# A change to a kernel

A Trainium2 kernel in raw Bass. Each change is traced through the code before it is run; then its result is given, and at the end why.

## The inputs

From the reference program:

~~~python
D_MODEL = 1024
BATCH = 1
SEQ = 256
DEPTH = 2
CHUNK = 64
Q_BLOCK = 128
PLE_DIM = 256
MLA_HEADS = 4
MLA_NOPE = 64
MLA_ROPE = 32
MLA_V = 64
MLA_Q_RANK = 192
MLA_KV_RANK = 128
ROPE_THETA = 10000.0
DIFF_HEADS = 4
DIFF_QK = 64
DIFF_V = 2 * DIFF_QK
SB_HEADS = 4
SB_D = 64
REL_BUCKETS = 32
REL_MAX_DIST = 128
N_EXPERTS = 16
N_GROUPS = 4
EXPERTS_PER_GROUP = N_EXPERTS // N_GROUPS
TOP_K = 2
D_EXPERT = 512
MLA_IN = MLA_Q_RANK + MLA_KV_RANK + MLA_ROPE
DIFF_IN = 2 * DIFF_HEADS * 2 * DIFF_QK + DIFF_HEADS * DIFF_V
SB_IN = 3 * SB_HEADS * SB_D
D_IN = MLA_IN + DIFF_IN + SB_IN
D_MIX = MLA_HEADS * MLA_V + DIFF_HEADS * DIFF_V + SB_HEADS * SB_D
DEEPNORM_ALPHA = (2 * DEPTH) ** 0.25
DEEPNORM_BETA = (8 * DEPTH) ** -0.25
EPS = 1e-5
NEG_INF = -1e30
GLA_HEADS = 4
GLA_DK = 128
GLA_DV = 128
GLA_QK = GLA_HEADS * GLA_DK
GLA_V = GLA_HEADS * GLA_DV
GLA_GATE_RANK = 16
GLA_GATE_NORM = 16.0
GLA_CHUNK = 64
GMLP_GROUPS = 4
GMLP_GROUP_CH = 128
GMLP_CHUNK = 128
MOBA_HEADS = 4
def setup_inputs(seed=0):
    out = dict(first_inputs(seed))
    for name, value in second_inputs(seed + 1).items():
        if name != "x":
            out[name + "_2"] = value
    return out
def setup_inputs(seed=0):
    import zlib
    import numpy as np
    out = dict(_drawn_inputs(seed))
    spreads = {}
    factors = {'mla_q_norm': 8.0,
     'mla_kv_norm': 4.767,
     'w_gate_up_2': 2.763,
     'b_gate_2': 7.772,
     'gla_norm_w_2': 27.333,
     'gmlp_ln_g_2': 51.629,
     'gmlp_ln_b_2': 48.596,
     'gmlp_b_s_2': 2.992}
    for name, (base, spread) in spreads.items():
        noise = np.random.default_rng([zlib.crc32(name.encode()), seed]).standard_normal(out[name].shape)
        drawn = base * np.exp(spread * noise) if base else spread * noise
        out[name] = __import__('jax').numpy.asarray(drawn.astype(out[name].dtype))
    for name, factor in factors.items():
        out[name] = (out[name] * factor).astype(out[name].dtype)
    return out
~~~

## The kernel

This version passes the check below. Parts that the changes do not touch are left out, as marked.

~~~python
from contextlib import ExitStack
import numpy as np
import concourse.mybir as mybir
F32 = mybir.dt.float32
F32R = mybir.dt.float32r
I32 = mybir.dt.int32
ALU = mybir.AluOpType
ACT = mybir.ActivationFunctionType
AX = mybir.AxisListType
P = 128
SLOTS = P // 2
GROUP = 4
S = 256
NT = S // P
D = 1024
KD = D // P
DEPTH = 2
# ... lines 18 to 33 left out
C_IDENT, C_TRI, C_ONES, C_SBKEEP, C_SBNEG, C_CAUSAL, C_CHUNK, C_SCAN, C_COL, C_RANK, C_SWAP, C_IOTA, C_FOLD = (
    0, 128, 256, 384, 512, 640, 768, 832, 1088, 1096, 1112, 1144, 1272)
N_CONST = 1272 + SLOTS
COL_INV1, COL_INV2, COL_SIGN, COL_NHALF, COL_PART, COL_STEP = range(6)
def constants():
# ... lines 39 to 56 left out
    c[:, C_COL + COL_NHALF] = -0.5
# ... lines 58 to 72 left out
def bcast_mid(ap, n):
    return ap.unsqueeze(1).to_broadcast([ap.shape[0], n, ap.shape[1]])
def bcast_last(ap, n):
    return ap.unsqueeze(2).to_broadcast([ap.shape[0], ap.shape[1], n])
def weight_plan(a):
# ... lines 78 to 90 left out
    for l in range(DEPTH):
# ... lines 92 to 99 left out
        for i in (1, 2, 3, 0):
            rows(f"w_o {i}", a["w_o"][l], 256 * i)
# ... lines 102 to 148 left out
    def mark(self, name, *label, by=1):
        self.count[name] = self.count.get(name, 0) + by
        if label:
            self.value[name, label] = self.count[name]
        return self.sem(name), by
# ... lines 154 to 157 left out
    def at(self, name, *label):
        return self.sem(name), self.value[name, label] if self.counted else 1
    def now(self, name):
        return self.sem(name), self.count.get(name, 0)
class Banks:
    def __init__(self, signals):
        self.signals, self.first = signals, {}
# ... lines 165 to 167 left out
    def hold(self, pe, label, banks, by):
        for sig, old in sorted({f for b in banks for f in self.former[b]}):
            pe.wait_ge(*self.signals.at(sig, old))
        for b in banks:
            self.former[b] = tuple((sig, label) for sig in by.split())
        self.first[label] = banks[0]
        return banks[0]
    def take(self, pe, label, by, n=1, among=8):
# ... lines 176 to 179 left out
        return self.hold(pe, label, list(range(b, b + n)), by)
    def wait_free(self, pe, bank):
        for sig, label in sorted({f for f in self.former[bank] if f}):
            pe.wait_ge(*self.signals.at(sig, label))
    def of(self, label):
        return self.first.get(label, 0)
# ... lines 186 to 193 left out
def build(nc, a, out):
    with ExitStack() as ctx:
        def sb(name, shape, dt=F32):
            return ctx.enter_context(nc.sbuf_tensor(name, shape, dt))
        sig = Signals(lambda name: ctx.enter_context(nc.semaphore(name)))
        banks = Banks(sig)
        UNIT = 2048
        NRAW, NSPLIT = 3, 3
# ... lines 202 to 210 left out
        small = sb("small", [P, 256])
        ARENA = 13568
        arena = sb("arena", [P, ARENA])
        opa = (sb("opa_hi", [P, KD, S], F32R), sb("opa_lo", [P, KD, S], F32R))
# ... lines 215 to 223 left out
        lam = sb("lam", [P, DEPTH, 4])
        rb_row = sb("rb_row", [P, 16])
        flags = sb("second_pass_flags", [P, DEPTH], I32)
        PS = ctx.enter_context(nc.psum_tensor("PS", [P, 8, 512], F32))
        ident = const[:, C_IDENT:C_IDENT + P]
        tri, ones = const[:, C_TRI:C_TRI + P], const[:, C_ONES:C_ONES + P]
        before = const[:, C_SBKEEP:C_SBKEEP + P]
# ... lines 231 to 233 left out
        col = lambda i: const[:, C_COL + i:C_COL + i + 1]
        cos1, sin1, cos2, sin2 = (rope_tab[:, i, :] for i in range(4))
        def mem(start, n):
            assert start + n <= ARENA
            return arena[:, start:start + n]
# ... lines 239 to 251 left out
        def places():
            last, found, nth = [None] * (NRAW + 3), [], 0
            for u, (name, *_) in enumerate(plan):
# ... lines 255 to 257 left out
                place = min(allowed, key=lambda i: -1 if last[i] is None else last[i])
# ... lines 259 to 284 left out
        def load_unit(sp, u):
            if u.former is not None:
                sp.wait_ge(*sig.at("w_lo", u.former, 1))
            if u.raw >= NRAW:
                l = int(u.name[-1])
                sp.wait_ge(*(sig.at("ps", f"mla y {l}"), sig.at("norm_dve", f"ln1 {l} new1"),
# ... lines 291 to 299 left out
        def split_vector(dve, u):
            for i, (c, e) in enumerate(u.halves):
                dve.wait_ge(*sig.at("w_hi", u.u, i))
                dve.tensor_tensor(u.flat[1][:, c:e], u.x[:, c:e], u.flat[0][:, c:e].bitcast(F32),
                                  ALU.subtract).then_inc(*sig.mark("w_lo", u.u, i))
# ... lines 305 to 330 left out
        def transpose(pe, o, i):
            n = i.shape[0]
            return pe.transpose(o, i, const[0:n, C_IDENT:C_IDENT + n])
        def project_T(pe, names, x, by, KC=KD, among=8, between=None, norm=None):
            for name in names:
                u = use(pe, name)
                b = banks.take(pe, name, by, among=among)
                for j in range(u.n // P):
                    if j and between is not None:
# ... lines 340 to 358 left out
        def project_rows(pe, label, names, n, x, by, among=8, at=None, between=None):
            b = [banks.hold(pe, f"{label} t{t}", (at[t],), by) if at else banks.take(pe, f"{label} t{t}", by, among=among)
                 for t in range(NT)]
            k0 = 0
            for name in names:
                if k0 and between is not None:
# ... lines 365 to 369 left out
                        last = rows_still(pe, PS[:, b[t], 0:n], u, at_k(x, kk, t * P, (t + 1) * P), at_k(u.pair, k, 0, n),
                                          kk == 0, kk == KD - 1, t == k == 0)
                    if t == 0 and name == names[-1]:
                        last.then_inc(*sig.mark("ps", f"{label} t0"))
# ... lines 374 to 380 stand in the diff
            groups = [(n,) for n in names[:-2]] + [names[-2:]] if turns else [(n,) for n in names]
# ... lines 382 to 387 stand in the diff
                        if t == 0:
                            use(pe, name)
                            if i < len(ready):
                                pe.wait_ge(*ready[i])
                        sp = final and name == names[-1]
                        for half in range(2):
                            for k in range(u.k):
                                last = rows_still(pe, PS[:, 4 + 2 * t + half, :], u,
                                                  at_k(x, kk + k, t * P, (t + 1) * P),
                                                  at_k(u.pair, k, 512 * half, 512 * half + 512), not begun and k == 0,
                                                  sp and k == u.k - 1, t == half == k == 0)
                        kk += u.k
                        if t == NT - 1:
                            last.then_inc(*sig.mark("ps", name))
                        elif sp:
                            last.then_inc(*sig.mark("ps", f"{label} t0"))
                k_of, begun = kk, True
            if final:
                sig.also("ps", f"{label} t1")
# ... lines 407 to 425 left out
        def turn_tile(pe, label, t):
            for half in range(2):
                pe.wait_ge(*sig.at("norm_dve", f"{label} new{t}{half}"))
                b = banks.hold(pe, f"{label} T{t}{half}", (4 + 2 * t + half,), "dve_took")
# ... lines 430 to 433 left out
        def rows_to_T(pe, label, first=0):
            for t in range(NT):
                keep_clock(pe, banks.turn % 4, 8 if t else first)
                turn_tile(pe, label, t)
        def turn_probs(pe, label, source, pairs, ok):
            pe.wait_ge(*ok)
            for i, b in enumerate(pairs):
                banks.hold(pe, f"{label} turn{i}", (b, b + 1), "dve_took" if i else "act_took")
# ... lines 442 to 445 left out
        def values_T(pe, o, v, w, hd):
            pe.matmul(o[:, 0:S], v[:, 0, hd, :], w[:, hd, 0:S], start=True, stop=False)
            return pe.matmul(o[:, P:S], v[:, 1, hd, :], w[:, hd, S:384], start=False, stop=True)
# ... lines 449 to 453 left out
        def scores(pe, label, t, kq, at=None):
            n, nb = seg(t)[1], 1 if t == 0 else 2
            b = banks.take(pe, label, "act_took", n=nb) if at is None else banks.hold(
# ... lines 457 to 461 left out
        def project_takes(e, feed, names, who, put):
            for i, name in enumerate(names):
                feed(name)
                if put is not None:
                    e.wait_ge(*sig.at("ps", name))
                    put(PS[:, banks.of(name), :].rearrange("p (j s) -> p j s", j=2), 2 * i).then_inc(*sig.mark(who, name))
        def rows_takes(e, feed, label, names, who, put):
            feed(*names)
            if put is not None:
# ... lines 471 to 475 left out
        def lo_part(dve, lo, view, hi):
            return dve.tensor_tensor(lo, view, hi.bitcast(F32), ALU.subtract)
# ... lines 478 to 489 left out
        unread, unread2 = mem(8192, D), mem(6144, 512)
        gained = mem(6144, NT * D).rearrange("p (t d) -> p t d", t=NT)
        stat = [small[:, 8 * t:8 * t + 8] for t in range(NT)]
        def norm_vector(dve, label, scale, turned=True):
            for t in range(NT):
                dve.wait_ge(*sig.at("ps", f"{label} t{t}"))
                dve.scalar_tensor_tensor(h[:, t, :], h[:, t, :], scale, acc(t), ALU.mult, ALU.add,
                                         accum_out=stat[t][:, 0:1]).then_inc(*sig.mark("dve_took", f"{label} t{t}"))
# ... lines 498 to 507 left out
                dve.wait_ge(*sig.at("junk_act", f"{label} squares{t}"))
# ... lines 509 to 518 left out
        def norm_squares(act, label, t):
            act.wait_ge(*sig.now("junk_act"))
            act.wait_ge(*sig.at("norm_dve", f"{label} mean{t}"))
            act.activation(unread[:, :], h[:, t, :], ACT.Square, bias=stat[t][:, 1:2],
                           accum_out=stat[t][:, 2:3]).then_inc(*sig.mark("junk_act", f"{label} squares{t}"))
        def norm_scalar(act, label, turned=True):
# ... lines 525 to 527 left out
                    turned_hi(act, label, t)
        def norm_gpsimd(pool, label):
            for t in range(NT):
                pool.wait_ge(*sig.at("norm_dve", f"{label} var{t}"))
# ... lines 532 to 540 stand in the diff
            dve.wait_ge(*sig.at("ps", label))
            fix(view).then_inc(*sig.mark(chain))
            dve.wait_ge(*sig.now(chain))
            dve.tensor_reduce(st[:, 0:4], view, AX.X, ALU.max, negate=True).then_inc(*sig.mark(chain))
            dve.wait_ge(*sig.now(chain))
            dve.tensor_scalar(st[:, 0:4], st[:, 0:4], scale, None, ALU.mult).then_inc(*sig.mark(chain, f"{label} max"))
        def softmax_scalar(act, label, t, scale, st, dst, chain):
            view = score_view(banks.of(label), t)
            act.wait_ge(*sig.at(chain, f"{label} max"))
            for hd in range(4):
                last = act.activation(dst[:, hd, :], view[:, hd, :], ACT.Exp, bias=st[:, hd:hd + 1], scale=scale,
                                      accum_out=st[:, 4 + hd:5 + hd])
            last.then_inc(*sig.mark("act_took", label))
        def softmax_scale(dve, label, st, dst, n, chain):
# ... lines 555 to 557 left out
            dve.tensor_tensor(dst, dst, bcast_last(st[:, 8:12], n), ALU.mult).then_inc(*sig.mark(chain, f"{label} probs"))
        def turn_takes(e, label, b, i, dst, put):
            e.wait_ge(*sig.at("ps", f"{label} turn{i}"))
            return put(dst[:, 2 * i:2 * i + 2, :], PS[:, b:b + 2, 0:384])
        def step(e, chain, ins, *label):
            ins.then_inc(*sig.mark(chain, *label))
            e.wait_ge(*sig.now(chain))
# ... lines 565 to 570 left out
        ang, turns, red = mem(2048, 256), mem(2304, 256), (mem(2560, 256), mem(2816, 256))
        posq = small[:, 184:248].rearrange("p (t q) -> p t q", t=NT)
# ... lines 573 to 591 left out
        def small_sync(sp):
            for dst, src in ((b1cols[:, :, 0], a["mla_q_norm"][:, 0:P]), (b1cols[0:64, :, 1], a["mla_q_norm"][:, P:Q_RANK]),
                             (b1cols[:, :, 2], a["mla_kv_norm"]), (b1cols[:, :, 3], a["diff_subln"]),
                             (b2cols[:, :, 4], a["gla_norm_w_2"])):
                sp.dma_start(dst, src.rearrange("l p -> p l")).then_inc(*sig.landing("small_in"))
# ... lines 597 to 602 left out
        def tables_scalar(act):
            def sines(blk):
                for part in range(2):
                    act.wait_ge(*sig.at("tab_dve", f"angle {blk}{part}"))
                    act.activation(rope_tab[:, 2 * blk + part, :], red[part], ACT.Sin,
                                   scale=col(COL_SIGN) if part else 1.0).then_inc(*sig.mark("tab_act", f"rope {blk}"))
# ... lines 609 to 627 left out
            for l in range(DEPTH):
                act.wait_ge(*sig.at("tab_dve", f"lambda sums {l}"))
                act.activation(lam[:, l, 0:2], lam[:, l, 0:2], ACT.Exp).then_inc(*sig.mark("tab_act", f"lambda {l}"))
        def tables_vector(dve):
            c = "tab_dve"
            def angles(blk):
                if blk:
                    dve.wait_ge(*sig.at("tab_act", f"rope {blk - 1}"))
                step(dve, c, dve.tensor_scalar(ang, posf[:, blk, :], col(COL_INV1 + blk), None, ALU.mult))
                for part in range(2):
                    r = red[part]
                    step(dve, c, dve.tensor_scalar(turns, ang, 1.0 / TWO_PI, 0.25 * (1 - part), ALU.mult, ALU.add))
                    step(dve, c, dve.tensor_scalar(turns, turns, MAGIC, None, ALU.add))
                    step(dve, c, dve.tensor_scalar(turns, turns, MAGIC, None, ALU.subtract))
                    step(dve, c, dve.scalar_tensor_tensor(r, turns, -PI1, ang, ALU.mult, ALU.add))
                    step(dve, c, dve.scalar_tensor_tensor(r, turns, -PI2, r, ALU.mult, ALU.add))
                    step(dve, c, dve.scalar_tensor_tensor(r, turns, -PI3, r, ALU.mult, ALU.add))
# ... lines 645 to 652 left out
            step(dve, c, dve.tensor_tensor(relb[:, 0, :], relb[:, 0, :], relb[:, 1, :], ALU.subtract))
            step(dve, c, dve.tensor_scalar(relb[:, 0, :], relb[:, 0, :], 8.0, None, ALU.mult))
            step(dve, c, dve.tensor_copy(steps_s[0][:, :], relb[:, 0, :]))
            dve.tensor_tensor(steps_s[1][:, :], relb[:, 0, :], steps_s[0][:, :].bitcast(F32), ALU.subtract).then_inc(
# ... lines 657 to 659 left out
            for i in range(16):
# ... lines 661 to 664 left out
                for t, k0, n in ((0, 0, P), (1, P, S)):
                    dve.scalar_tensor_tensor(past[i % 2][:, :, k0:k0 + n], bcast_mid(posk[:, 0:n], 2), col(COL_STEP),
                                             bcast_last(posq[:, t, 2 * i:2 * i + 2], n), ALU.subtract, ALU.is_ge).then_inc(
# ... lines 668 to 670 left out
            for l in range(DEPTH):
                for j in range(2):
                    v = lam_in[:, 2 * j, l, :]
                    step(dve, c, dve.tensor_tensor(v, v, lam_in[:, 2 * j + 1, l, :], ALU.mult))
                    dve.tensor_reduce(lam[:, l, j:j + 1], v, AX.X, ALU.add).then_inc(*sig.mark(c, f"lambda sums {l}"))
# ... lines 676 to 681 left out
            for l in range(DEPTH):
                dve.wait_ge(*sig.at("tab_act", f"lambda {l}"))
                step(dve, c, dve.tensor_tensor(lam[:, l, 2:3], lam[:, l, 0:1], lam[:, l, 1:2], ALU.subtract))
                lam_init = 0.8 - 0.6 * float(np.exp(-0.3 * l))
                dve.tensor_scalar(lam[:, l, 3:4], lam[:, l, 2:3], lam_init, None, ALU.add).then_inc(*sig.mark(c, "lambdas"))
# ... lines 687 to 717 left out
        mv = mem(12800, 512).rearrange("p (t h d) -> p t h d", t=NT, h=4)
# ... lines 719 to 725 left out
        M1, MT = T3, T2
# ... lines 727 to 730 left out
        sneg = bcast_mid(const[:, C_SBNEG:C_SBNEG + P], 4)
        ms = small[:, 16:32]
        st_mla = [small[:, 112 + 12 * t:124 + 12 * t] for t in range(NT)]
        st_diff = [[small[:, 32 + 24 * m + 12 * t:44 + 24 * m + 12 * t] for t in range(NT)] for m in range(2)]
        so1 = small[:, 80:112]
# ... lines 736 to 739 left out
        def half_rows(b, hd):
            return PS[64 * (hd % 2):64 * (hd % 2) + 64, b, (hd // 2) * S:(hd // 2 + 1) * S]
        def tensor_block1(pe, tables, l):
# ... lines 743 to 745 left out
            project_T(pe, L("diff q0"), hT, "act_took")
# ... lines 747 to 775 left out
            for taken in ("diff q0", "diff q1", "diff k0", "diff k1"):
# ... lines 777 to 791 left out
            pe.wait_ge(*sig.at("mla_pool", n_("up weights")))
            pe.wait_ge(*sig.at("act_took", n_("crow T1")))
            b = banks.hold(pe, n_("mla v"), (1,), "act_took")
# ... lines 795 to 798 left out
            b = banks.hold(pe, n_("mla k"), (2,), "act_took")
# ... lines 800 to 803 left out
            b = banks.hold(pe, n_("mla qv"), (4, 5), "act_took dve_took")
# ... lines 805 to 812 left out
            for i, b in ((0, 0), (1, 4)):
                banks.hold(pe, n_(f"sb z{i}"), (b, b + 1), "act_took")
                for j in range(2):
                    hd = 2 * i + j
                    pe.matmul(PS[:, b + j, 0:S], sb_k(hd)[:, 0:P], sb_q(hd), start=True, stop=True)
                    last = pe.matmul(PS[:, b + j, S:384], sb_k(hd)[:, P:S], sb_q(hd)[:, P:S], start=True, stop=True)
                last.then_inc(*sig.mark("ps", n_(f"sb z{i}")))
# ... lines 820 to 827 stand in the diff
                    last = pe.matmul(o, AT[:, hd, t * P:(t + 1) * P], dv[:, 0, hd, :], start=True, stop=t == 0)
                    if t == 1:
                        last = pe.matmul(o, AT[:, hd, S:384], dv[:, 1, hd, :], start=False, stop=True)
                last.then_inc(*sig.mark("ps", n_(f"diff o{t}")))
            banks.hold(pe, n_("sb later"), (4, 5, 6, 7), "dve_took")
            pe.wait_ge(*sig.at("sb_dve", n_("softplus")))
            for hd in range(4):
# ... lines 835 to 841 stand in the diff
                scores(pe, n_(f"mla s{t}"), t, lambda hd, t, n: (qf[0:96, hd, t * P:(t + 1) * P], kf[0:96, hd, 0:n]),
# ... lines 843 to 849 stand in the diff
            pe.wait_ge(*sig.at("sb_act", n_("weights")))
            b = banks.hold(pe, n_("sb y"), (3,), "act_took dve_took")
            for hd in range(4):
                last = values_T(pe, half_rows(b, hd), sv, z, hd)
            last.then_inc(*sig.mark("ps", n_("sb y")))
            pe.wait_ge(*sig.at("diff_dve", n_("y lo 1")))
# ... lines 856 to 868 stand in the diff
            u = use(pe, n_("ple proj"))
            banks.turn = 1
            for half in range(2):
                for t in range(NT):
# ... lines 873 to 877 left out
                if half == 0:
                    turn_tile(pe, n_("ln1"), 0)
            sig.also("ps", n_("ple proj"))
        def scalar_block1(act, feed, tables, l):
# ... lines 882 to 884 left out
            into = lambda dst: lambda view, c: copy(dst[:, c:c + 2, :], view)
            project_takes(act, feed, L("diff q0"), "act_took", into(dqT))
            project_takes(act, feed, L("diff q1"), "act_took", into(dqT[:, 2:4, :]))
            for name, dst in (("diff k0", dkT), ("diff k1", dkT[:, 2:4, :])):
# ... lines 889 to 892 left out
                into(dst)(PS[:, banks.of(n_(name)), :].rearrange("p (j s) -> p j s", j=2), 0).then_inc(
# ... lines 894 to 904 left out
            for t in range(NT):
                squares(act, crow[:, t, 0:Q_RANK], ms[:, 2 * t:2 * t + 1])
                squares(act, crow[:, t, Q_RANK:], ms[:, 2 * t + 1:2 * t + 2], n_("mla squares"))
# ... lines 908 to 915 left out
            def diff_exp(t, m):
                k0, n = seg(t)
                softmax_scalar(act, n_(f"diff s{t}{m}"), t, 0.125, st_diff[m][t], (A1, A2)[m][:, :, k0:k0 + n], "diff_dve")
# ... lines 919 to 929 left out
            for t in range(NT):
                act.wait_ge(*sig.at("ps", n_(f"crow T{t}")))
                b, s = banks.of(n_(f"crow T{t}")), slice(t * P, (t + 1) * P)
                act.activation(cqT[:, 0, s], PS[:, b, 0:P], ACT.Copy, scale=g[:, 0:1])
                act.activation(cqT[0:64, 1, s], PS[0:64, b, P:2 * P], ACT.Copy, scale=g[0:64, 1:2])
                act.activation(ckvT[:, s], PS[:, b, 2 * P:3 * P], ACT.Copy, scale=g[:, 2:3]).then_inc(
# ... lines 936 to 939 left out
            copy(mv.rearrange("p t h d -> p (t h d)"), PS[:, banks.of(n_("mla v")), :]).then_inc(
# ... lines 941 to 948 left out
            turn_takes(act, n_("diff"), 6, 0, AT, copy).then_inc(*sig.mark("act_took", n_("diff") + " turn0"))
            for i in range(2):
                act.wait_ge(*sig.at("ps", n_(f"sb z{i}")))
                b = banks.of(n_(f"sb z{i}"))
                act.activation(z[:, 2 * i:2 * i + 2, :], PS[:, b:b + 2, 0:384], ACT.Copy, scale=0.125).then_inc(
                    *sig.mark("act_took", n_(f"sb z{i}")))
            feed(n_("diff v0"))
            act.wait_ge(*sig.at("sb_dve", n_("minus size")))
            step(act, "sb_act", act.activation(ex, ex, ACT.Exp, scale=-1.0))
# ... lines 958 to 985 stand in the diff
            turn_takes(act, n_("mla"), 0, 0, MT, copy).then_inc(*sig.mark("act_took", n_("mla") + " turn0"))
            feed(n_("w_o 3"))
            act.wait_ge(*sig.at("ps", n_("mla y")))
            hi_part(act, opa[0][:, 0:2, :], one_bank(banks.of(n_("mla y")), 2)).then_inc(*sig.mark("act_took", n_("mla y")))
            feed(n_("w_o 0"))
            norm_squares(act, n_("ln1"), 0)
            for half in range(2):
# ... lines 993 to 996 left out
                if half == 0:
                    turned_hi(act, n_("ln1"), 0)
                    norm_squares(act, n_("ln1"), 1)
            turned_hi(act, n_("ln1"), 1)
            feed(n_("ple proj"))
        def vector_block1(dve, feed, tables, l):
# ... lines 1003 to 1005 left out
            feed(n_("diff q0"))
# ... lines 1007 to 1023 left out
            step(dve, "dve_took", dve.tensor_tensor(kr2, PS[64:96, banks.of(n_("kr swap")), 0:S], sin1[64:96, :], ALU.mult),
                 n_("kr swap"))
            dve.wait_ge(*sig.now(c))
            dve.tensor_tensor(kf[64:96, :, :], bcast_mid(kr, 4), bcast_mid(kr2, 4), ALU.add).then_inc(*sig.mark(c, n_("k rope")))
            dve.wait_ge(*sig.at("junk_act", n_("mla squares")))
# ... lines 1029 to 1042 left out
            def diff_max(t, m):
                k0, n = seg(t)
                softmax_vector(dve, n_(f"diff s{t}{m}"), t, 0.125, st_diff[m][t],
                               lambda v: dve.tensor_tensor(v, v, bias8[:, :, k0:k0 + n], ALU.add), c)
            def diff_probs(t):
                k0, n = seg(t)
                s1, s2 = A1[:, :, k0:k0 + n], A2[:, :, k0:k0 + n]
# ... lines 1050 to 1058 stand in the diff
            diff_max(0, 1)
            feed(n_("sb q"))
            diff_max(1, 0)
            diff_max(1, 1)
# ... lines 1063 to 1074 left out
            qv = two_banks(banks.of(n_("mla qv")))
            dve.wait_ge(*sig.at(c, n_("k rope")))
            dve.tensor_tensor(qr, qv[64:96, :, :], bcast_mid(cos1[64:96, :], 4), ALU.mult).then_inc(*sig.mark(c))
            step(dve, "dve_took", dve.tensor_tensor(qr2, qv[96:128, :, :], bcast_mid(sin1[96:128, :], 4), ALU.mult), n_("mla qv"))
# ... lines 1079 to 1096 stand in the diff
            def mla_max(t):
                k0, n = seg(t)
                softmax_vector(dve, n_(f"mla s{t}"), t, float((64 + 32) ** -0.5), st_mla[t], lambda v: dve.tensor_tensor(
                    v[0:64, :, n - 64:n], v[0:64, :, n - 64:n], bcast_mid(chunk_mask, 4), ALU.add), "mla_dve")
# ... lines 1101 to 1121 stand in the diff
                *sig.mark("dve_took", n_("sb y")))
            mla_probs(1)
            feed(n_("w_o 2"))
            turn_takes(dve, n_("mla"), 2, 1, MT, copy).then_inc(*sig.mark("dve_took", n_("mla") + " turn1"))
            dve.wait_ge(*sig.at("ple_act", n_("p hi")))
            lo_part(dve, opb[1][:, 0:2, :], pT, opb[0][:, 0:2, :]).then_inc(*sig.mark("ple_dve", n_("p")))
            feed(n_("w_o 3"))
            dve.wait_ge(*sig.at("act_took", n_("mla y")))
            lo_part(dve, opa[1][:, 0:2, :], one_bank(banks.of(n_("mla y")), 2), opa[0][:, 0:2, :]).then_inc(
                *sig.mark("dve_took", n_("mla y")))
            feed(n_("w_o 0"))
            if l == 0:
                dve.wait_ge(*sig.at("small_in", "all"))
            norm_vector(dve, n_("ln1"), ALPHA)
            feed(n_("ple proj"))
        def gpsimd_block1(pool, l):
# ... lines 1138 to 1146 left out
            pool.tensor_copy(su_vn, su_kv[:, :, 64:128]).then_inc(*sig.mark("mla_pool", n_("up weights")))
# ... lines 1148 to 1150 left out
            rstd(pool, so1[:, 16:24], so1[:, 8:16]).then_inc(*sig.mark("diff_pool", n_("rstd")))
            norm_gpsimd(pool, n_("ln1"))
# ... lines 1153 to 1162 left out
        most = small[:, 136:137]
        flat2 = lambda v: v[:, :, :].rearrange("p k s -> p (k s)")
        h_split = tuple(flat2(v).rearrange("p (t k f) -> p t k f", t=NT, k=KD) for v in opa)
# ... lines 1166 to 1170 left out
        gate_of = lambda group: small[:, 138 + GROUP * (group % 2):138 + GROUP * (group % 2) + GROUP]
# ... lines 1172 to 1174 left out
        def tensor_experts(pe, l):
# ... lines 1176 to 1178 left out
            def first_gate(t):
                for k in range(KD):
                    if k % 4 == 0:
                        pe.wait_ge(*sig.at("dve_took", n_("ln1") + f" T{t}{k // 4}"))
# ... lines 1183 to 1186 left out
            turn_tile(pe, n_("ln1"), 1)
            pe.wait_ge(*sig.at("dve_took", n_("ln1") + " T11"))
# ... lines 1189 to 1200 left out
            project_tiles(pe, (n_("ple gate 1"), n_("ple gate 2")), hT, "act_took", among=4)
# ... lines 1202 to 1208 left out
            project_tiles(pe, (n_("ple gate 3"),), hT, "act_took", among=4)
# ... lines 1210 to 1299 left out
            for t in range(NT):
                banks.hold(pe, n_("ln2") + f" t{t}", (4 + 2 * t, 5 + 2 * t), "dve_took")
# ... lines 1302 to 1315 left out
            sig.also("ps", n_("ln2") + " t1")
            pe.wait_ge(*sig.at("route_dve", n_("flag")))
        def scalar_experts(act, feed, l):
# ... lines 1319 to 1362 left out
            def down(e_):
                feed(n_(f"down {e_} 0"), n_(f"down {e_} 1"))
                act.wait_ge(*sig.at("dve_took", n_(f"pick gate {e_ // GROUP}")))
                for half in range(2):
# ... lines 1367 to 1370 left out
                    act.activation(y_e[0][:, half, :], PS[:, banks.of(name), :], ACT.Copy,
                                   scale=gate_of(e_ // GROUP)[:, e_ % GROUP:e_ % GROUP + 1]).then_inc(*sig.mark("moe_act", name))
# ... lines 1373 to 1385 left out
        def route_vector(dve, l):
# ... lines 1387 to 1403 left out
            step(dve, "dve_took", dve.tensor_copy(sc, PS[:, banks.of(n_("router T")), 0:32].rearrange("p (t e) -> p t e", t=NT)),
                 n_("router T"))
# ... lines 1406 to 1413 left out
            step(dve, c, dve.tensor_tensor(s4, s4, bcast_last(i8, 4), ALU.mult))
            step(dve, c, dve.tensor_scalar(i8, i8, 1.0, -NEG, ALU.subtract, ALU.mult))
            step(dve, c, dve.tensor_tensor(s4, s4, bcast_last(i8, 4), ALU.add))
# ... lines 1417 to 1436 left out
            dve.tensor_reduce(most, PS[:, b, 32:48], AX.X, ALU.max).then_inc(*sig.mark("dve_took", n_("counts")))
# ... lines 1438 to 1441 left out
        def vector_experts(dve, feed, l):
# ... lines 1443 to 1464 left out
            dve.tensor_copy(gT[:, :], PS[0:16, banks.of(n_("slot T")), 0:S]).then_inc(*sig.mark("dve_took", n_("slot T")))
# ... lines 1466 to 1477 left out
                    dve.tensor_copy(picked_to(k), picked_from(name)).then_inc(*sig.mark("dve_took", name))
                name = n_(f"pick gate {group}")
                dve.wait_ge(*sig.at("ps", name))
                dve.tensor_copy(gate_of(group), PS[:, banks.of(name), 0:GROUP]).then_inc(*sig.mark("dve_took", name))
# ... lines 1482 to 1484 left out
                dve.tensor_tensor(hidT, sil, PS[:, banks.of(name), 256:512], ALU.mult).then_inc(*sig.mark("dve_took", name))
# ... lines 1486 to 1488 left out
            def down(e_):
                feed(n_(f"down {e_} 0"), n_(f"down {e_} 1"))
                for half in range(2):
                    name = n_(f"down {e_} half {half}")
                    dve.wait_ge(*sig.at("moe_act", name))
                    dve.scalar_tensor_tensor(y_e[1][:, half, :], PS[:, banks.of(name), :],
                                             gate_of(e_ // GROUP)[:, e_ % GROUP:e_ % GROUP + 1], y_e[0][:, half, :].bitcast(F32),
                                             ALU.mult, ALU.subtract).then_inc(*sig.mark("dve_took", name))
# ... lines 1497 to 1508 left out
        def gpsimd_experts(pool, l):
# ... lines 1510 to 1517 left out
            def hot_rows(e_):
                pool.tensor_scalar(from_slot, slot_b[:, e_, :], col(COL_PART), None, ALU.is_equal).then_inc(
# ... lines 1520 to 1538 left out
        def tensor_again(pe, l):
            c, v = f"again{l}_pe", f"again{l}_dve"
            pe.wait_ge(*sig.at(v, "ready"))
# ... lines 1542 to 1578 left out
        def vector_again(dve, l):
# ... lines 1580 to 1583 left out
            step(dve, c, dve.scalar_tensor_tensor(gate, slot, float(SLOTS), gate, ALU.is_ge, ALU.mult), "ready")
# ... lines 1585 to 1596 left out
        def sync_again(sp, l):
            for e_ in range(N_EXP):
                sp.wait_ge(*(sig.at(f"again{l}_pe", f"down {e_ - 1}") if e_ else sig.at(f"again{l}_dve", "ready")))
# ... lines 1600 to 1629 left out
        so2 = small[:, 136:168]
        sz = [small[:, 168 + 8 * t:176 + 8 * t] for t in range(NT)]
        st_mix = [small[:, 112 + 12 * t:124 + 12 * t] for t in range(NT)]
# ... lines 1633 to 1637 left out
        def tensor_block2(pe, l):
            L = lambda *names: tuple(f"{n} {l}" for n in names)
            n_ = lambda name: f"{name} {l}"
            project_tiles(pe, L("gla v0"), hT, "act_took", among=4, norm="ln2 1" if l == 0 else "ln2b 0")
            project_tiles(pe, L("gla v1"), hT, "act_took")
            project_T(pe, L("gla q0", "gla q1"), hT, "act_took")
# ... lines 1644 to 1695 left out
            project_rows(pe, n_("gmlp v"), L("gmlp v0", "gmlp v1"), 512, hT, "act_took", between=lambda: gla_rows(0))
            gla_rows(1)
            project_T(pe, L("mix q0", "mix q1"), hT, "act_took")
# ... lines 1699 to 1704 left out
            def swap(dst, w):
                pe.wait_ge(*sig.at("act_took", n_(f"mix {w}1")))
                b = banks.take(pe, n_(f"mix {w} swap"), "dve_took", n=2)
                for j in range(2):
                    last = pe.matmul(two_banks(b)[0:32, 2 * j:2 * j + 2, :], swap32, dst[0:32, 2 * j:2 * j + 2, :], start=True,
# ... lines 1710 to 1734 left out
            pe.wait_ge(*sig.at("act_took", n_("mix") + " turn0"))
            pe.wait_ge(*sig.at("dve_took", n_("mix") + " turn1"))
# ... lines 1737 to 1755 left out
        def scalar_block2(act, feed, l):
# ... lines 1757 to 1787 left out
            act.activation(ebp, ebp, ACT.Ln, bias=1.0).then_inc(*sig.mark(c, n_("log")))
            feed(n_("gla g0"))
            act.wait_ge(*sig.at("gla_dve", n_("decay to end")))
            act.activation(ebp, ebn, ACT.Exp, scale=1.0 / 16).then_inc(*sig.mark(c, n_("decay")))
            act.activation(la, la, ACT.Exp, scale=1.0 / 16).then_inc(*sig.mark(c, n_("to end")))
            act.activation(ebn, ebn, ACT.Exp, scale=-1.0 / 16).then_inc(*sig.mark(c, n_("growth")))
# ... lines 1794 to 1845 left out
            turn_takes(act, n_("mix"), 4, 0, MTT, copy).then_inc(*sig.mark("act_took", n_("mix") + " turn0"))
# ... lines 1847 to 1851 left out
            for i in range(2):
                act.wait_ge(*sig.at("merge_dve", n_(f"merged 2 {i}2")))
                hi_part(act, opa[0][:, 4 * i:4 * i + 4, :], mT[:, 4 * i:4 * i + 4, :]).then_inc(
# ... lines 1855 to 1858 left out
            for i in range(N_STAGE + 1):
                if i < N_STAGE:
# ... lines 1861 to 1870 left out
                    hi_part(act, opa[0][:, q:q + 2, :], relu2[i % 2]).then_inc(*sig.mark("ff_act", n_(f"up {i}")))
# ... lines 1872 to 1875 left out
        def vector_block2(dve, feed, l):
# ... lines 1877 to 1893 left out
            dve.wait_ge(*sig.at("gla_act", n_("log")))
# ... lines 1895 to 1899 left out
            dve.tensor_tensor(la16, bc16[:, :, 63:64].to_broadcast([P, 16, 64]), bc16, ALU.subtract).then_inc(
# ... lines 1901 to 1927 left out
            for t in range(NT):
# ... lines 1929 to 1932 left out
                dve.tensor_scalar(v, v, s6[:, 1:2], None, ALU.subtract).then_inc(*sig.mark(c, n_(f"centred {t}")))
            dve.wait_ge(*sig.at("junk_act", n_("gla squares")))
# ... lines 1935 to 1939 left out
            dve.tensor_tensor(o8, o8, bcast_last(so2[:, 16:24], P), ALU.mult).then_inc(*sig.mark("gla_dve", n_("rows")))
            for t in range(NT):
                s6 = sz[t]
                dve.wait_ge(*sig.at("junk_act", n_(f"gmlp squares {t}")))
# ... lines 1944 to 1965 left out
                step(dve, "dve_took", dve.tensor_tensor(tmpr[0:32, :, :], two_banks(banks.of(n_(f"mix {w} swap")))[0:32, :, :],
                                                        sin, ALU.mult), n_(f"mix {w} swap"))
# ... lines 1968 to 1980 left out
                dve.tensor_tensor(zT[:, :, s], vs[:, :, s], sg_bs, ALU.add).then_inc(*sig.mark("dve_took", n_("gmlp vs")))
# ... lines 1982 to 2003 left out
                            dve.tensor_tensor(m, view, s, ALU.mult).then_inc(*sig.mark("dve_took", name))
                        else:
                            step(dve, "dve_took", dve.tensor_tensor(s, view, s, ALU.mult), name)
                            dve.wait_ge(*sig.now("merge_dve"))
                            dve.tensor_tensor(m, m, s, ALU.add).then_inc(*sig.mark("merge_dve", n_(f"merged {i} {half}{c}")))
            def split_merged(i):
                dve.wait_ge(*sig.at("merge_act", n_(f"split {i}")))
                lo_part(dve, opa[1][:, 4 * i:4 * i + 4, :], mT[:, 4 * i:4 * i + 4, :], opa[0][:, 4 * i:4 * i + 4, :]).then_inc(
# ... lines 2012 to 2015 left out
            turn_takes(dve, n_("mix"), 6, 1, MTT, dve.tensor_copy).then_inc(*sig.mark("dve_took", n_("mix") + " turn1"))
# ... lines 2017 to 2026 left out
            for i in range(N_STAGE + 1):
                if i < N_STAGE:
# ... lines 2029 to 2034 left out
                    lo_part(dve, opa[1][:, q:q + 2, :], relu2[i % 2], opa[0][:, q:q + 2, :]).then_inc(
# ... lines 2036 to 2063 left out
        def param(sp, label, *pairs):
            for dst, src in pairs:
                sp.dma_start(dst, src).then_inc(*sig.landing("params_in", label))
# ... lines 2067 to 2074 left out
        def before_unit(sp, name, l):
# ... lines 2076 to 2081 left out
            if name == "w_o 0":
                sp.wait_ge(*sig.at("ps", f"mla qv {l}"))
                sp.wait_ge(*sig.at("mla_pool", f"up weights {l}"))
                norm_params(sp, f"ln1 {l}", a["ln1_g"][l], a["ln1_b"][l])
                sp.wait_ge(*sig.at("ps", f"mla s1 {l}"))
# ... lines 2087 to 2108 left out
        def sync_program(sp):
            x_in(sp)
            first, ends = NRAW, [place["diff q0 1"] + NRAW, place["gla v0 0"] + NRAW]
# ... lines 2112 to 2115 left out
            for l, end in enumerate(ends):
# ... lines 2117 to 2119 left out
                first = end
# ... lines 2121 to 2211 left out
        sig.restart(counted=True)
# ... lines 2213 to 2237 left out
~~~

## The check

Each version is built for the chip and then run in the instruction-level simulator with its race detector on. The run must end, and the outputs must be finite and agree with the reference within bounds. A version can fail by a data race, a semaphore race, a deadlock, NaN or inf, wrong values, a read of memory that it has not written, or a refusal by the build. The simulator fills memory that was never written with NaN and refuses most reads of bytes that still belong to an earlier tile.

## Change 1, to the kernel above

~~~diff
--- before.py
+++ after.py
@@ -374,7 +374,7 @@
                 last.then_inc(*sig.mark("ps", name))
                 k0 += u.k
             sig.also("ps", f"{label} t1")
-        def accumulate_rows(pe, names, x, k_of, label, first, final, ready=(), turns=False):
+        def accumulate_rows(pe, names, x, k_of, label, first, final, ready=(), turns=False, midway=None):
             if first:
                 for t in range(NT):
                     banks.hold(pe, f"{label} t{t}", (4 + 2 * t, 5 + 2 * t), "dve_took")
@@ -382,6 +382,8 @@
             begun = not first
             for group in groups:
                 for t in range(NT):
+                    if t and midway is not None:
+                        midway()
                     kk = k_of
                     for i, name in enumerate(group):
                         u = units[place[name]]
@@ -532,9 +534,9 @@
                 rstd(pool, stat[t][:, 4:5], stat[t][:, 3:4]).then_inc(*sig.mark("norm_pool", f"{label} rstd{t}"))
         def rstd(pool, dst, var):
             return pool.tensor_tensor(dst, var, col(COL_NHALF).to_broadcast([P, var.shape[1]]), ALU.pow)
-        def squares(act, src, total, *label, dst=None):
+        def squares(act, src, total, *label, dst=None, scale=1.0):
             act.wait_ge(*sig.now("junk_act"))
-            act.activation((unread if dst is None else dst)[:, 0:src.shape[1]], src, ACT.Square, accum_out=total).then_inc(
+            act.activation((unread if dst is None else dst)[:, 0:src.shape[1]], src, ACT.Square, scale=scale, accum_out=total).then_inc(
                 *sig.mark("junk_act", *label))
         def softmax_vector(dve, label, t, scale, st, fix, chain):
             view = score_view(banks.of(label), t)
@@ -820,8 +822,8 @@
             project_rows(pe, n_("diff v"), L("diff v0", "diff v1"), 512, hT, "act_took", at=(6, 7))
             pe.wait_ge(*sig.at("act_took", n_("diff") + " turn0"))
             pe.wait_ge(*sig.at("dve_took", n_("diff") + " turn1"))
-            pe.wait_ge(*sig.at("act_took", n_("diff v") + " t1"))
-            for t in range(NT):
+            for t in range(NT):
+                pe.wait_ge(*sig.at("act_took", n_("diff v") + f" t{t}"))
                 b = banks.hold(pe, n_(f"diff o{t}"), (2 + t,), "act_took")
                 for hd in range(4):
                     o = one_bank(b, 4)[:, hd, :]
@@ -835,7 +837,8 @@
                 pe.matmul(PS[:, 4 + hd, 0:S], tri, sp_[:, hd, 0:S], start=True, stop=False)
                 pe.matmul(PS[:, 4 + hd, P:S], ones, sp_[:, hd, S:384], start=False, stop=True)
                 last = pe.matmul(PS[:, 4 + hd, S:384], tri, sp_[:, hd, S:384], start=True, stop=True)
-            last.then_inc(*sig.mark("ps", n_("sb later")))
+                if hd % 2:
+                    last.then_inc(*sig.mark("ps", n_(f"sb later {hd // 2}")))
             pe.wait_ge(*sig.at("act_took", n_("mla v")))
             pe.wait_ge(*sig.at("mla_dve", n_("q rope")))
             for t in range(NT):
@@ -843,7 +846,7 @@
                        at=(2, 0)[t])
             pe.wait_ge(*sig.at("diff_dve", n_("rows")))
             for t in range(NT):
-                b = banks.hold(pe, n_(f"diff y{t}"), ((3, 2)[t],), "act_took")
+                b = banks.hold(pe, n_(f"diff y{t}"), (3 + t,), "act_took")
                 for hd in range(4):
                     last = transpose(pe, PS[:, b, hd * P:(hd + 1) * P], orow1[:, t, hd, :])
                 last.then_inc(*sig.mark("ps", n_(f"diff y{t}")))
@@ -856,13 +859,14 @@
             accumulate_rows(pe, L("w_o 1", "w_o 2"), opa, 2, n_("ln1"), True, False)
             turn_probs(pe, n_("mla"), M1, (0, 2), sig.at("mla_dve", n_("mla s1") + " probs"))
             pe.wait_ge(*sig.at("dve_took", n_("sb y")))
-            accumulate_rows(pe, L("w_o 3"), opa, 6, n_("ln1"), False, False)
-            pe.wait_ge(*sig.at("act_took", n_("mla") + " turn0"))
-            pe.wait_ge(*sig.at("dve_took", n_("mla") + " turn1"))
-            b = banks.hold(pe, n_("mla y"), (0,), "act_took dve_took")
-            for hd in range(4):
-                last = values_T(pe, half_rows(b, hd), mv, MT, hd)
-            last.then_inc(*sig.mark("ps", n_("mla y")))
+            def mla_y():
+                pe.wait_ge(*sig.at("act_took", n_("mla") + " turn0"))
+                pe.wait_ge(*sig.at("dve_took", n_("mla") + " turn1"))
+                b = banks.hold(pe, n_("mla y"), (0,), "act_took dve_took")
+                for hd in range(4):
+                    last = values_T(pe, half_rows(b, hd), mv, MT, hd)
+                last.then_inc(*sig.mark("ps", n_("mla y")))
+            accumulate_rows(pe, L("w_o 3"), opa, 6, n_("ln1"), False, False, midway=mla_y)
             pe.wait_ge(*sig.at("dve_took", n_("mla y")))
             accumulate_rows(pe, L("w_o 0"), opa, 0, n_("ln1"), False, True)
             pe.wait_ge(*sig.at("ple_dve", n_("p")))
@@ -958,28 +962,29 @@
             act.activation(ex, ex, ACT.Ln, bias=1.0).then_inc(*sig.mark("sb_act", n_("log")))
             rows_takes(act, feed, n_("diff v"), L("diff v1"), "act_took",
                        lambda view, t: copy(dv[:, t, :, :], view.rearrange("p (h d) -> p h d", h=4)))
+            act.activation(mem(9216, 1), col(COL_NHALF), ACT.Exp)
             for t in range(NT):
                 act.wait_ge(*sig.at("ps", n_(f"diff o{t}")))
                 copy(orow1[:, t, :, :], one_bank(banks.of(n_(f"diff o{t}")), 4)).then_inc(*sig.mark("act_took", n_(f"diff o{t}")))
                 act.wait_ge(*sig.now("act_took"))
                 for hd in range(4):
                     squares(act, orow1[:, t, hd, :], so1[:, 4 * t + hd:4 * t + hd + 1], n_("diff squares"),
-                            dst=mem(9216, 512))
+                            dst=mem(9216, 512), scale=st_diff[0][t][:, 8 + hd:9 + hd])
             feed(n_("w_o 1"))
             def mla_exp(t):
                 k0, n = seg(t)
                 softmax_scalar(act, n_(f"mla s{t}"), t, float((64 + 32) ** -0.5), st_mla[t], M1[:, :, k0:k0 + n], "mla_dve")
-            mla_exp(0)
-            act.wait_ge(*sig.at("sb_dve", n_("log weights")))
+            act.wait_ge(*sig.at("dve_took", n_("sb later")))
             act.activation(z, z, ACT.Exp).then_inc(*sig.mark("sb_act", n_("weights")))
             for t in range(NT):
                 act.wait_ge(*sig.at("ps", n_(f"diff y{t}")))
                 step(act, "act_took", act.activation(y_raw[t], one_bank(banks.of(n_(f"diff y{t}")), 4), ACT.Copy,
                                                      scale=b1cols[:, l, 3:4]), n_(f"diff y{t}"))
                 hi_part(act, opa[0][:, 2:6, t * P:(t + 1) * P], y_raw[t]).then_inc(*sig.mark("diff_act", n_(f"y hi {t}")))
-            mla_exp(1)
+            mla_exp(0)
             act.wait_ge(*sig.at("ps", n_("sb y")))
             hi_part(act, opa[0][:, 6:8, :], one_bank(banks.of(n_("sb y")), 2)).then_inc(*sig.mark("act_took", n_("sb y")))
+            mla_exp(1)
             feed(n_("w_o 2"))
             act.wait_ge(*sig.at("p_in", l))
             hi_part(act, opb[0][:, 0:2, :], pT).then_inc(*sig.mark("ple_act", n_("p hi")))
@@ -1050,9 +1055,8 @@
                 for m in range(2):
                     dve.wait_ge(*sig.at("act_took", n_(f"diff s{t}{m}")))
                     step(dve, c, dve.reciprocal(st_diff[m][t][:, 8:12], st_diff[m][t][:, 4:8]))
-                f1, f2 = (st_diff[m][t][:, 8:12] for m in range(2))
-                step(dve, c, dve.tensor_scalar(f2, f2, lam[:, l, 3:4], None, ALU.mult))
-                dve.tensor_tensor(s1, s1, bcast_last(f1, n), ALU.mult).then_inc(*sig.mark(c))
+                f2 = st_diff[1][t][:, 8:12]
+                step(dve, c, dve.scalar_tensor_tensor(f2, f2, lam[:, l, 3:4], st_diff[0][t][:, 4:8], ALU.mult, ALU.mult))
                 step(dve, c, dve.tensor_tensor(s2, s2, bcast_last(f2, n), ALU.mult))
                 dve.tensor_tensor(s1, s1, s2, ALU.subtract).then_inc(*sig.mark(c, n_(f"probs {t}")))
             diff_max(0, 0)
@@ -1079,18 +1083,19 @@
             dve.wait_ge(*sig.now(c))
             dve.tensor_tensor(qf[64:96, :, :], qr, qr2, ALU.add).then_inc(*sig.mark(c, n_("q rope")))
             turn_takes(dve, n_("diff"), 2, 1, AT, copy).then_inc(*sig.mark("dve_took", n_("diff") + " turn1"))
-            feed(n_("diff v0"))
             c = "sb_dve"
             dve.wait_ge(*sig.at("act_took", n_("sb z1")))
             dve.scalar_tensor_tensor(ex, z, -1.0, z, ALU.mult, ALU.max).then_inc(*sig.mark(c, n_("minus size")))
+            feed(n_("diff v0"))
             dve.wait_ge(*sig.at("sb_act", n_("log")))
             step(dve, c, dve.scalar_tensor_tensor(sp_, z, 0.0, ex, ALU.max, ALU.add))
             for q0 in (0, S):
                 dve.tensor_tensor(sp_[:, :, q0:q0 + P], sp_[:, :, q0:q0 + P], keep, ALU.mult).then_inc(
                     *sig.mark(c, n_("softplus")))
+            for q0 in (0, S):
+                dve.tensor_tensor(z[:, :, q0:q0 + P], z[:, :, q0:q0 + P], sneg, ALU.add).then_inc(
+                    *sig.mark(c, n_("logits masked")))
             feed(n_("diff v1"))
-            dve.wait_ge(*sig.at("ps", n_("sb later")))
-            step(dve, "dve_took", dve.tensor_tensor(z, z, PS[:, 4:8, 0:384], ALU.subtract), n_("sb later"))
             c = "diff_dve"
             dve.wait_ge(*sig.at("junk_act", n_("diff squares")))
             dve.tensor_scalar(so1[:, 8:16], so1[:, 0:8], 1.0 / P, EPS_LN, ALU.mult, ALU.add).then_inc(*sig.mark(c, n_("diff var")))
@@ -1101,21 +1106,26 @@
             def mla_probs(t):
                 k0, n = seg(t)
                 softmax_scale(dve, n_(f"mla s{t}"), st_mla[t], M1[:, :, k0:k0 + n], n, "mla_dve")
-            mla_max(0)
+            dve.wait_ge(*sig.at("sb_dve", n_("logits masked")))
+            for i in range(2):
+                dve.wait_ge(*sig.at("ps", n_(f"sb later {i}")))
+                zi = z[:, 2 * i:2 * i + 2, :]
+                dve.tensor_tensor(zi, zi, PS[:, 4 + 2 * i:6 + 2 * i, 0:384], ALU.subtract).then_inc(
+                    *sig.mark("dve_took", n_("sb later")))
             dve.wait_ge(*sig.at("diff_pool", n_("rstd")))
             lam_init = 0.8 - 0.6 * float(np.exp(-0.3 * l))
-            step(dve, c, dve.tensor_scalar(so1[:, 16:24], so1[:, 16:24], 1.0 - lam_init, None, ALU.mult))
+            over_sum = small[:, 32:56].rearrange("p (t n) -> p t n", t=NT)[:, :, 8:12]
+            rstd8 = so1[:, 16:24].rearrange("p (t h) -> p t h", t=NT)
+            step(dve, c, dve.scalar_tensor_tensor(rstd8, rstd8, 1.0 - lam_init, over_sum, ALU.mult, ALU.mult))
             o8 = orow1.rearrange("p t h d -> p (t h) d")
             dve.tensor_tensor(o8, o8, bcast_last(so1[:, 16:24], P), ALU.mult).then_inc(*sig.mark(c, n_("rows")))
-            for q0 in (0, S):
-                dve.tensor_tensor(z[:, :, q0:q0 + P], z[:, :, q0:q0 + P], sneg, ALU.add).then_inc(
-                    *sig.mark("sb_dve", n_("log weights")))
-            mla_max(1)
+            feed(n_("w_o 1"))
+            mla_max(0)
             for t in range(NT):
                 s = slice(t * P, (t + 1) * P)
                 dve.wait_ge(*sig.at("diff_act", n_(f"y hi {t}")))
                 lo_part(dve, opa[1][:, 2:6, s], y_raw[t], opa[0][:, 2:6, s]).then_inc(*sig.mark(c, n_(f"y lo {t}")))
-            feed(n_("w_o 1"))
+            mla_max(1)
             mla_probs(0)
             dve.wait_ge(*sig.at("act_took", n_("sb y")))
             lo_part(dve, opa[1][:, 6:8, :], one_bank(banks.of(n_("sb y")), 2), opa[0][:, 6:8, :]).then_inc(
~~~

### Trace

1. Hunks in order.
- `accumulate_rows` gains `midway`, called before tile `t=1`.
- `squares` gains `scale`.
- PE: the `diff v` wait becomes per tile.
- PE: `sb later` is marked on `ps` after heads 1 and 3.
- PE: `diff y` banks go from (3,2) to (3,4).
- PE: `mla y` (bank 0) moves inside `w_o 3`.
- ACT: a dummy Exp into `mem(9216, 1)`; squares scaled by `st_diff[0][t][:, 8+hd]`; the `z` Exp waits on `dve_took "sb later"`; `mla_exp(0)` and `mla_exp(1)` move later.
- DVE `diff_probs`: `s1` is no longer normalised; `f2` takes the factor sum1.
- DVE: `feed("diff v0")` moves; the `sneg` mask moves ahead; the subtract moves later, in two halves; `rstd8` takes `over_sum`; `mla_max` and `feed("w_o 1")` move.

2. Arithmetic. Old probabilities: A1/sum1 − lam·A2/sum2. New: `f2 = (1/sum2)·lam·sum1`, so `s1 − s2` is sum1 times the old value, and `orow1` row q, head hd carries sum1. Square computes (scale·x)² with scale 1/sum1, which gives the old variance. `over_sum`: `small[:, 32:56]` split by t gives columns 40:44 and 52:56; `st_diff[0][t]` starts at 32+12t, its 8:12 are 40:44 and 52:56. These match, and the `(t h)` order equals `so1[:, 4*t+hd]`. Both are indexed by query partition. The reciprocals are written by DVE in `diff_probs`, upstream of `probs t`, the turn and `diff o`, which ACT waits for. Masking before subtracting only reorders a sum. `st_diff[0][t][:, 4:8]` is read after `act_took "diff s{t}0"`.

3. Is the earlier mask ordered with readers of `z`? The `sp_` instruction reads `z` under `step`, which waits for its completion; `minus size` is covered through `sb_act "log"`. PE reads `sp_`, not `z`, in `sb later`. The subtract waits on `logits masked`, the value after both masks, since `mark` overwrites the label. ACT's Exp waits on `dve_took "sb later"`, likewise the second half's value. The chain mask, subtract, Exp is closed.

4. Deadlock through the banks? PE order: `sb later` (4–7), `mla s0` (2), `mla s1` (0,1), wait `rows`, `diff y0` (3), `diff y1` (4), `sb y` (3), `w_o 1`, `w_o 2`, `mla turn` (0,1 and 2,3).
- `mla s0` needs `act_took "diff o0"`; ACT gives that before any moved instruction.
- `rows` on DVE now follows only `diff squares`, the subtracts and `rstd`, all independent of later PE work.
- `diff y0` needs `diff o1`; `diff y1` needs `dve_took "sb later"`, marked before `rows`. The old bank 2 would have needed `act_took "mla s0"`, now after the `diff y` takes; bank 4 avoids that cycle.
- `sb y` needs `weights` and `act_took "diff y0"`, both ahead of `mla_exp(0)`.
- `ln1 t0` holds (4,5): formers `act_took "diff y1"` and `dve_took "sb later"`.
- ACT `mla_exp(0)` needs `mla_max(0)`, which DVE issues before waiting for `y hi`. DVE then runs `y lo`, `mla_max(1)` (PE marked `mla s1` long before), `mla_probs(0)`, waits `act_took "sb y"`, which ACT marks after `mla_exp(0)`, then `mla_probs(1)` after `mla_exp(1)`.
No cycle among these.

5. Feeds. DVE's `feed("w_o 1")` waits on `w_hi`, which ACT splits right after the squares. ACT's `feed("w_o 2")` comes after `mla_exp(1)`, as before; DVE's after `mla_probs(1)`. `mla_exp(1)` now needs PE's `sb y`, which precedes `w_o 1` on PE. ACT's `feed("w_o 1")` may need a split buffer released by PE: with `NSPLIT = 3` and that feed unmoved, its place relative to PE's `diff v` is unchanged; the slot logic is left out. DVE's `feed("diff v0")` now waits for `sb z1`, which PE marks before `diff v`.

6. PSUM collisions. The Trainium skill, "PSUM — Partial Sum Buffer", states that two engines on the same bank and quadrant at once collide, reads included. First half: DVE reads banks 4,5 after `sb later 0` (hd=1) while PE writes 6,7 for hd=2,3; matmuls complete in program order there, so the mark on hd=1's last matmul covers hd=0. `mla_max(0)` writes bank 2 while ACT reads banks 3,4; `mla_max(1)` uses 0,1. Bank 3 in `sb y`: DVE's `lo_part` waits for ACT's take. All banks are disjoint or ordered.

7. `midway`. For `L("w_o 3")` with `turns=False` there is one group, so `mla_y` runs once, between t=0 (banks 4,5) and t=1 (banks 6,7). Its `start=True` touches bank 0 only, so the open groups keep their written-bits. It waits on ACT's `turn0` (before `feed("w_o 3")`) and DVE's `turn1` (before `feed("w_o 3")`); neither needs `ps "w_o 3"`. `ps "mla y"` is now marked before `ps "w_o 3"`; ACT's `feed("w_o 0")` follows its `mla y` take and is not blocked by that order. `hi_part` writes `opa[0][:, 0:2]` while PE reads k=6,7: different bytes.

8. Per-tile `diff v` wait. t=0 reads `dv[:, 0]` after `diff v t0`; t=1 reads both after `t1`. Each read has its wait.

9. The dummy Exp. It writes `arena[:, 9216]`, with no wait before it and no `then_inc`. Its input `col(COL_NHALF)` is a written constant. The next ACT write to those bytes is the first `squares`, `dst[:, 0:128]` of `mem(9216, 512)`. Between them stand `ps "diff o0"`, the copy, and `act.wait_ge(*sig.now("act_took"))`. That wait is on the copy's completion, issued after the dummy. The Trainium skill, "PSUM — Partial Sum Buffer", gives ScalarE a strict FIFO queue with engine-attached updates firing at completion; `softmax_scalar` marks only its last activation on the same ground. The square therefore follows the dummy.

10. Earlier owners of byte column 9216. The squares were ordered after PE's `diff o0`; the dummy is ordered only after `diff v t1`. A buffer at 9216 still read by PE's `diff o` (AT) is excluded: squares of t=0 already run while `diff o1` reads AT. `z`, `ex` and `sp_` stay live past the squares, `dv` past those of t=0, and they cannot lie there. A1 is consumed by the turn, taken by ACT (`turn0`) earlier, and A2 by DVE's subtract before it; PE's `turn1` transposes precede `diff v` on PE, whose mark ACT waits for. `unread` ends at 8192+1024 = 9216. The arena map is left out.

11. Arena reuse under the moved `mla_exp`. `M1 = T3` is written later than before, never earlier. `z`'s Exp now precedes it. `MT = T2` is written after the turn, in unchanged order. `y lo` and `y_raw` keep their waits.

12. Same-engine chains on DVE. Removing the `s1` multiply drops one `mark(c)`; the subtract still follows a `step`, and `s1` is covered by the `act_took` waits. `rstd8` is stepped before `o8`. The `step` removed from the subtract also ordered it before later DVE work; no later DVE instruction touches `z`. `scalar_tensor_tensor` inputs all start at partition 0 in SBUF; an fp32 `[P,1]` scale pointer is legal for ACTIVATE.

13. Semaphore ambiguity. `dve_took`, `act_took`, `ps`, `sb_dve` each have one incrementing engine. The removed labels `log weights` and `ps "sb later"` have no printed waiter left; the hold label uses `dve_took "sb later"`, still marked.

14. Weighing. No certain fault was found. The riskiest new accesses are the unsignalled write to `mem(9216, 1)`, closed by `act.wait_ge(*sig.now("act_took"))`, and `diff y1` in bank 4, closed by the hold's wait on `dve_took "sb later"`. A data race is the likeliest failure should one occur; the version is expected to pass.

Verdict before the run: it passes the check (chance of passing: 77 in 100).

### Result

The version passed the check. It also gave the right result on a Trainium2 chip.

## Why change 1 passed

A near version deadlocked:

~~~text
DeadlockException: Deadlock detected!
simulate(): machine quiescent with 49 timeline(s) still parked — deadlock:
  core 0 I-110: parked on SemWait { wait: SyncWait { sync_type: semaphore, id: 105, ant_name: Some("w_lo"), wait_mode: sem_ge_imm, wait_value: Some(30), wait_reg: None }, receive_overhead_ns: 0 }
  core 0 I-1434: parked on SemWait { wait: SyncWait { sync_type: semaphore, id: 111, ant_name: Some("norm_dve"), wait_mode: sem_ge_imm, wait_value: Some(3), wait_reg: None }, receive_overhead_ns: 35 }
[cut]
~~~

From that version to this one:

~~~diff
--- before.py
+++ after.py
@@ -847,5 +847,5 @@
             pe.wait_ge(*sig.at("diff_dve", n_("rows")))
             for t in range(NT):
-                b = banks.hold(pe, n_(f"diff y{t}"), ((3, 2)[t],), "act_took")
+                b = banks.hold(pe, n_(f"diff y{t}"), (3 + t,), "act_took")
                 for hd in range(4):
                     last = transpose(pe, PS[:, b, hd * P:(hd + 1) * P], orow1[:, t, hd, :])
~~~

The fragile place is the PSUM bank of `diff y1`. The change moves `mla_exp(0)` on ACT to after the loop that takes `diff y0` and `diff y1`. The deciding rule is in the code: `hold` makes PE wait for the former taker of a bank, `pe.wait_ge(*self.signals.at(sig, old))`.

With `((3, 2)[t],)`, `diff y1` takes bank 2, last held by `mla s0` (`at=(2, 0)[t]`), which is released by `act_took` inside `mla_exp(0)`. ACT reaches that call only after its wait on `ps "diff y1"`, which PE marks only after the hold. Each waits on the other. In the kernel before the change, bank 2 was safe because `mla_exp(0)` stood ahead of the `diff y` takes.

`(3 + t,)` gives bank 4, last held by `sb later`. DVE releases it through `dve_took` before it marks `rows`, which PE has already waited for.

The near version stopped with 49 timelines parked. The message is cut and does not name the pair. I-110 on `w_lo` 30 and I-1434 on `norm_dve` 3 are likely downstream: DVE stalls at `y hi 1`, ahead of `feed(n_("w_o 2"))` and `norm_vector`. The right result on a chip comes from a separate run.

The trace in hindsight. Step 4 decided it: it named the cycle through bank 2 and `act_took "mla s0"`, and the near version, differing in that line, deadlocked. One clause of step 10 does not hold by the printed code: `ex` is not shown to stay live past the squares. Its last printed reader is DVE's `step` that writes `sp_`, ahead of `feed(n_("diff v1"))`.

Step 5 rested on left-out slot logic for the feeds, and step 10 on the left-out arena map; the pass settles both for this build. Step 9 ordered the dummy Exp by the completion of a later ScalarE instruction; the skill page states a strict FIFO queue for ScalarE, and completion order in words for matmuls. The race detector raised nothing there.

To carry over. When a change moves the instruction that releases a PSUM bank to a later point in its engine's program, list every later hold of that bank and check that the releasing engine does not wait for that hold's result before it releases.
